# A change to a kernel

A Trainium2 kernel in raw Bass. Each change is traced through the code before it is run; then its result is given, and at the end why.

## The inputs

From the reference program:

~~~python
D_MODEL = 2048
BATCH = 1
SEQ = 256
DEPTH = 1
HEAD_DIM = 128
N_HEADS_DSA = 8
N_HEADS_MOBA = 8
KV_LATENT = 256
IDX_HEADS = 16
IDX_DIM = 64
DSA_TOPK_MAX = 256
MOBA_BLOCK = 256
MOBA_TOPK_MAX = 3
N_MEM = 256
N_HEADS_MEM = 4
D_FF = -(-8 * D_MODEL // (3 * 256)) * 256
ATTN_Q_BLOCK = 128
MOBA_Q_BLOCK = 64
DSA_WIDTH = N_HEADS_DSA * HEAD_DIM
MOBA_WIDTH = N_HEADS_MOBA * HEAD_DIM
MEM_WIDTH = N_HEADS_MEM * HEAD_DIM
SPLIT_SIZES = (DSA_WIDTH, KV_LATENT, IDX_HEADS * IDX_DIM, IDX_DIM, IDX_HEADS,
               MOBA_WIDTH, MOBA_WIDTH, MOBA_WIDTH, D_MODEL, D_MODEL)
IN_WIDTH = sum(SPLIT_SIZES)
ALPHA = (2.0 * DEPTH) ** 0.25
BETA = (8.0 * DEPTH) ** -0.25
LN_EPS = 1e-5
CHUNK = 64
Q_BLOCK = 128
N_HEADS = 4
BRANCH_W = N_HEADS * HEAD_DIM
N_BRANCH = 3
LEFT_CHUNKS = 8
BAND = (LEFT_CHUNKS + 1) * CHUNK
MAX_REL = 128
N_REL = 2 * MAX_REL + 1
QKVG_COLS = N_BRANCH * 4 * BRANCH_W
IN_COLS = QKVG_COLS + N_HEADS + N_BRANCH * D_MODEL
EPS = 1e-6
NEG = -1e30
def setup_inputs(seed=0):
    out = dict(first_inputs(seed))
    for name, value in second_inputs(seed + 1).items():
        if name != "x":
            out[name + "_2"] = value
    return out
def setup_inputs(seed=0):
    import zlib
    import numpy as np
    out = dict(_drawn_inputs(seed))
    spreads = {}
    factors = {'b_gate': 8.0,
     'kv_norm_g': 8.0,
     'idx_k_norm_g': 8.0,
     'idx_k_norm_b': 8.0,
     'norm_g_2': 7.067,
     'b_f_2': 64.0,
     'b_gate_2': 8.0,
     'qk_norm_g_2': 8.0}
    for name, (base, spread) in spreads.items():
        noise = np.random.default_rng([zlib.crc32(name.encode()), seed]).standard_normal(out[name].shape)
        drawn = base * np.exp(spread * noise) if base else spread * noise
        out[name] = __import__('jax').numpy.asarray(drawn.astype(out[name].dtype))
    for name, factor in factors.items():
        out[name] = (out[name] * factor).astype(out[name].dtype)
    return out
~~~

## The kernel

This version passes the check below. Parts that the changes do not touch are left out, as marked.

~~~python
from contextlib import ExitStack, contextmanager
import concourse.bass as bass
from concourse import mybir
F32 = mybir.dt.float32
F32R = mybir.dt.float32r
ACT = mybir.ActivationFunctionType
ALU = mybir.AluOpType
AX = mybir.AxisListType
ds = bass.ds
P = 128
S = 256
R = S // P
D = 2048
KT = D // P
HD = 128
NB = 512
GK = 2
# ... lines 18 to 26 left out
ALPHA = 2.0 ** 0.25
# ... lines 28 to 46 left out
LN_FILL = (3, 6, 3, 4, 5)
# ... lines 48 to 63 left out
class Counts:
# ... lines 65 to 67 left out
    def value(self, name, back=0):
        fixed = self.base.get(name, 0) + self.local.get(name, 0) - back
        if self.loop_at is None:
            return fixed
        i, key = self.loop_at
        step = self.per.get((key, name), 0)
        assert fixed > 0 or step == 0 or self.per.get("counting"), (key, name, fixed)
        return fixed + i * step if step else fixed
    def next(self, name, n=1):
        self.local[name] = self.local.get(name, 0) + n
        return self.value(name)
    def mark(self, mark, name):
        self.per[("mark", mark)] = self.value(name)
    def at(self, mark):
        return self.per.get(("mark", mark), 1)
# ... lines 83 to 100 left out
def two_blocks(nc, a, out, per):
    ctx = ExitStack()
    with ctx:
        def sb(name, shape, dt=F32):
            return ctx.enter_context(nc.sbuf_tensor("b_" + name, shape, dt))
        sems = {}
        def sem(name):
            if name not in sems:
                sems[name] = ctx.enter_context(nc.semaphore("s_" + name))
            return sems[name]
# ... lines 111 to 113 left out
        x_hi = sb("x_hi", [P, KT, S], F32R)
        x_lo = sb("x_lo", [P, KT, S], F32R)
        vec_a = sb("vec_a", [P, D])
        vec_b = sb("vec_b", [P, D])
        ident = sb("ident", [P, P])
# ... lines 119 to 122 left out
        nat = sb("nat", [P, R, NB])
# ... lines 124 to 136 left out
        stats = sb("stats", [P, R, 4, 6])
        mv = sb("mv", [P, R, 2])
        sd = sb("sd", [P, R * 4])
        rstd = sb("rstd", [P, R * 4])
# ... lines 141 to 143 left out
        mem_max = sb("mem_max", [P, H_MEM, R])
        mem_sum = sb("mem_sum", [P, H_MEM, R])
# ... lines 146 to 152 stand in the diff
        (qi_st, relu_s, score, lat_nat, lat_t, kidx2, kidx_t, w_uk_st, bias_d, bias_m, w_idx, kv_g,
         ik_g, ik_b) = shared(
# ... lines 155 to 175 left out
        g_col = sb("g_col", [P, KT], F32)
# ... lines 177 to 185 left out
        x_res = sb("x_res", [P, R, D])
# ... lines 187 to 198 left out
        ps = ctx.enter_context(nc.psum_tensor("b_ps", [P, 8, NB], F32))
        ACC, TP, SC, AUX, PT, OT = 0, 2, 4, 5, 6, 7
        MEM_SC, MEM_PT = (SC, AUX, PT, OT), (TP, TP + 1, SC, AUX)
# ... lines 202 to 207 stand in the diff
            return x.rearrange("p a n -> p (a n)")
        def width(g):
            return FIRST_W if isinstance(g, int) and 1 <= g // (KT // GK) < 2 else NB
        @block.sync
        def _(sp):
# ... lines 213 to 229 left out
            def x_chunk(n):
                cols = slice(n * NB, (n + 1) * NB)
# ... lines 232 to 296 left out
        def _(pool):
            c = Counts("pool", per)
            def load(dst, src, name, **how):
                pool.dma_start(dst, src, **how).then_inc(sem(name), 16)
            def rows(v):
                return v.partition_broadcast(P)
            pool.memset(ident[:, :], 0.0).then_inc(sem("pool_step"), 1)
            pool.wait_ge(sem("pool_step"), c.next("pool_step"))
            pool.affine_select(out=ident[:, :], in_=ident[:, :], compare_op=ALU.not_equal, fill=1.0,
                               base=0, pattern=[[-1, P]], channel_multiplier=1).then_inc(sem("ident"), 1)
# ... lines 307 to 309 left out
            pool.memset(ones[:, :], 1.0).then_inc(sem("pool_step"), 1)
            pool.wait_ge(sem("pool_step"), c.next("pool_step"))
            pool.memset(causal[:, :], 0.0).then_inc(sem("pool_step"), 1)
            pool.wait_ge(sem("pool_step"), c.next("pool_step"))
            pool.memset(strict_t[:, :], 0.0).then_inc(sem("pool_step"), 1)
            pool.wait_ge(sem("pool_step"), c.next("pool_step"))
            pool.memset(lower[:, :], 1.0).then_inc(sem("pool_step"), 1)
            pool.wait_ge(sem("pool_step"), c.next("pool_step"))
            pool.iota(bias_m[:, 0:P], pattern=[[1, P]], base=0, channel_multiplier=-1,
                      allow_small_or_imprecise_dtypes=True).then_inc(sem("pool_step"), 1)
            pool.wait_ge(sem("pool_step"), c.next("pool_step"))
            pool.iota(bias_m[:, P:CW], pattern=[[1, S]], base=-P, channel_multiplier=-1,
                      allow_small_or_imprecise_dtypes=True).then_inc(sem("pool_step"), 1)
            pool.wait_ge(sem("pool_step"), c.next("pool_step"))
# ... lines 324 to 326 left out
                    .then_inc(sem("pool_step"), 1)
                pool.wait_ge(sem("pool_step"), c.next("pool_step"))
                pool.affine_select(out=bias_m[:, lo:hi], in_=bias_m[:, lo:hi], compare_op=ALU.is_ge,
                                   fill=NEG, base=t * P, pattern=[[-1, hi - lo]], channel_multiplier=1)\
                    .then_inc(sem("pool_step"), 1)
                pool.wait_ge(sem("pool_step"), c.next("pool_step"))
# ... lines 333 to 335 left out
                    .then_inc(sem("pool_step"), 1)
                pool.wait_ge(sem("pool_step"), c.next("pool_step"))
            pool.affine_select(out=lower[:, :], in_=lower[:, :], compare_op=ALU.is_ge, fill=0.0,
                               base=0, pattern=[[-1, P]], channel_multiplier=1).then_inc(sem("pool_step"), 1)
            pool.wait_ge(sem("pool_step"), c.next("pool_step"))
            pool.memset(score[:, :], 0.0).then_inc(sem("const"), 1)
            side = S - 1 - MAX_REL
            row = gate_b[0:H_B2, 0, 0:2 * S - 1]
# ... lines 344 to 346 left out
                pool.tensor_copy(edge, row[:, at:at + 1].to_broadcast([H_B2, side])).then_inc(sem("pool_step"), 1)
                pool.wait_ge(sem("pool_step"), c.next("pool_step"))
            load(ext, row, "ext")
            pool.wait_ge(sem("tp_free"), c.at("q_idx"))
# ... lines 351 to 367 left out
            def stage_heads(name, n, q_src, v_src):
                with c.loop(pool, name, n) as i:
                    pool.wait_ge(sem("s_done"), i + c.at(name + "s"))
                    pool.tensor_copy(q_st[:, :], flat(q_src[:, ds(i, 1), :])).then_inc(sem("q_staged"), 1)
                    pool.wait_ge(sem("o_done"), i + c.at(name + "o"))
                    pool.tensor_copy(v_st[:, :, :], v_src[:, :, ds(i * HD, HD)]).then_inc(sem("v_staged"), 1)
            def merge(name, merged, gate, tiles):
                with c.loop(pool, name, D // NB) as i:
                    cols = ds(i * NB, NB)
                    for r in range(R):
                        pool.wait_ge(sem(f"tile_out{r}"), i + tiles + 1)
# ... lines 379 to 382 left out
            pool.wait_ge(sem("s_done"), H_MOBA + c.at("mobas"))
# ... lines 384 to 386 left out
            pool.wait_ge(sem("tile_out1"), c.at("merged"))
            load(vec_a[:, :], rows(a["ln_g"][0, :]), "vec")
            load(vec_b[:, :], rows(a["ln_b"][0, :]), "vec")
            pool.wait_ge(sem("tp_free"), c.at("fed"))
# ... lines 391 to 396 stand in the diff
            load(wf[:, :, :], a["w_in_2"][:, C_F:C_F + H_B2].rearrange("(t p) n -> p t n", p=P), "small2")
            pool.memset(upto[:, :, :], 1.0).then_inc(sem("pool_step"), 1)
            pool.wait_ge(sem("pool_step"), c.next("pool_step"))
            for t in range(R):
# ... lines 401 to 427 stand in the diff
            load(vec_a[:, :], rows(a["b_gate_2"][0, 0:D]), "vec")
            pool.wait_ge(sem("ext"), 32)
            for n in range(3):
                pool.wait_ge(sem("tp_free"), c.at(f"q2_{n}"))
                pool.wait_ge(sem("tile_out1"), c.at(f"v2_{n}"))
                stage_heads(f"branch{n}", H_B2, q2_t if n < 2 else k2_t, v2)
                if n < 2:
                    pool.wait_ge(sem("tile_out1"), c.at(f"gates2_{n}"))
                    load(vec_a[:, :], rows(a["b_gate_2"][0, (n + 1) * D:(n + 2) * D]), "vec")
                if n == 0:
                    pool.wait_ge(sem("s_read"), c.at("forget"))
                    pool.wait_ge(sem("tile_out1"), c.at("ups0") + 4)
# ... lines 440 to 449 left out
        def _(pe):
            c = Counts("pe", per)
            mm, T = nc.tensor.matmul, nc.tensor.transpose
# ... lines 453 to 509 left out
                pe.wait_ge(sem("tp_free"), c.value("tp_free"))
# ... lines 511 to 516 left out
                            ins.then_inc(sem("tp_done"), 1)
# ... lines 518 to 523 left out
            def feed_batch(src, t):
                for kk in range(2):
                    for r in range(R):
                        ins = T(ps[:, TP + t % 2, kk * S + r * P:kk * S + (r + 1) * P],
                                src[:, r, (2 * t + kk) * P:(2 * t + kk + 1) * P], ident[:, :])
                ins.then_inc(sem("tp_done"), 1)
                c.next("tp_free")
            def keep_warm(n):
                for _ in range(n):
                    T(ps[:, OT, 0:P], ident[:, :], ident[:, :])
            def feed_weights(src, ready, **how):
                pe.wait_ge(sem("tp_free"), c.value("tp_free"))
# ... lines 536 to 542 left out
                def before(j):
                    issued = min(j + 2, KT // 2)
                    pe.wait_ge(sem("tp_free"), c.value("tp_free", issued - j - 1))
                def after(j):
                    if j + 2 < KT // 2:
                        ready(j + 2)
                        feed_batch(src, j + 2)
# ... lines 550 to 588 stand in the diff
                for r in range(R):
                    c.next(f"tile_out{r}")
# ... lines 591 to 605 left out
            def weigh(bank, col, v0, v1):
                mm(ps[:, bank, col:col + S], v0, probs_t[:, 0:S], start=True, stop=False)
                return mm(ps[:, bank, col + P:col + S], v1, probs_t[:, S:CW], start=False, stop=True)
# ... lines 609 to 616 left out
            pe.wait_ge(sem("ident"), 1)
# ... lines 618 to 632 left out
                pe.wait_ge(sem("tp_free"), c.value("tp_free"))
# ... lines 634 to 636 left out
                T(ps[:, TP, S:S + P], kidx2[:, 0, :], ident[:, :]).then_inc(sem("tp_done"), 1)
# ... lines 638 to 641 left out
                ins.then_inc(sem("tp_done"), 1)
# ... lines 643 to 725 left out
                pe.wait_ge(sem("tp_free"), c.value("tp_free", 0 if t == 0 else 1))
# ... lines 727 to 736 left out
            def fed_by(batches):
                def before(j):
                    issued = KT // 2 - len([q for q in batches if q >= j])
                    pe.wait_ge(sem("tp_free"), c.value("tp_free", issued - j - 1))
# ... lines 741 to 751 left out
                        feed_one(mem_nat, batches[j])
                return hook
# ... lines 754 to 760 stand in the diff
                        chunk_of(batches[j])
                        feed_one(x_res, batches[j])
# ... lines 763 to 766 left out
            weights(before=lambda j: pe.wait_ge(sem("tp_free"), x_fed + j + 1), hook=feed_x(FED_X[1]))
# ... lines 768 to 784 left out
                    pe.wait_ge(sem("tp_free"), c.value("tp_free"))
# ... lines 786 to 829 left out
                        pe.wait_ge(sem("tp_free"), c.value("tp_free"))
# ... lines 831 to 884 left out
                pe.wait_ge(sem("tp_free"), c.value("tp_free"))
# ... lines 886 to 925 left out
        def _(act):
            c = Counts("act", per)
            def split():
                g = c.value("hi")
                if isinstance(g, int) and g >= N_GROUPS:
                    return
                slot = (c.base.get("hi", 0) + c.local.get("hi", 0)) % SLOTS
                parts = 2 if isinstance(g, int) and (width(g) == FIRST_W or G_UV <= g < G_UV + H_DSA * HD // NB) else 1
                act.wait_ge(sem(f"landed{slot}"), c.next(f"landed{slot}", 16 * parts))
                used = c.value("hi", SLOTS - 1)
                if some(used):
                    act.wait_ge(sem("w_used"), used)
                n = width(g)
                act.activation(w_hi[:, slot, :, 0:n], stage[:, slot, :, 0:n], ACT.Copy)\
                   .then_inc(sem("hi"), 1)
                c.next("hi")
# ... lines 942 to 958 left out
                        act.wait_ge(sem("tp_done"), c.value("tp_done"))
# ... lines 960 to 968 left out
            def hi_batch(dst, t, scale=None):
                act.wait_ge(sem("tp_done"), c.next("tp_done"))
                if scale is None:
                    ins = act.activation(dst, ps[:, TP + t % 2, :].rearrange("p (k s) -> p k s", k=2), ACT.Copy)
                else:
                    for k in range(2):
                        ins = act.activation(dst[:, k, :], ps[:, TP + t % 2, k * S:(k + 1) * S], ACT.Identity,
                                             scale=scale[:, 2 * t + k:2 * t + k + 1])
                ins.then_inc(sem("hi_t"), 1)
# ... lines 978 to 980 left out
            def hi_rows(t, r, scale=None):
                act.wait_ge(sem("tp_done"), c.next("tp_done"))
# ... lines 983 to 985 left out
                if scale is None:
                    ins = act.activation(dst, src, ACT.Copy)
                else:
                    for k in range(2):
# ... lines 990 to 1007 stand in the diff
                act.wait_ge(sem("var"), c.next("var"))
                act.activation(x, x, ACT.Sqrt).then_inc(sem("root"), 1)
            def exps():
                act.wait_ge(sem("nmax"), c.next("nmax"))
                c.next("s_read")
                for t, (lo, hi) in enumerate(TILE_COLS):
                    ins = act.activation(logits[:, 0, lo:hi], logits[:, 0, lo:hi], ACT.Exp,
                                         bias=nmax[:, t:t + 1], accum_out=rsum[:, t:t + 1])
                ins.then_inc(sem("exp_done"), 1)
            def probs_out(used):
                act.wait_ge(sem("t_done"), c.next("t_done"))
                act.wait_ge(sem(used), c.value(used))
                act.activation(probs_t[:, 0:CW], ps[:, PT, 0:CW], ACT.Copy).then_inc(sem("pt_ready"), 1)
            def out_hi(dst):
                act.wait_ge(sem("o_done"), c.next("o_done"))
                act.activation(dst, ps[:, OT, 0:S], ACT.Copy).then_inc(sem("oh_done"), 1)
# ... lines 1024 to 1152 left out
            def mem_exps(h):
                act.wait_ge(sem("nmax"), c.next("nmax"))
                for r in range(R):
                    ins = act.activation(mem_exp[h][:, r * S:(r + 1) * S],
                                         ps[:, MEM_SC[h], r * S:(r + 1) * S], ACT.Exp, scale=SCALE,
                                         bias=mem_max[:, h, r:r + 1], accum_out=mem_sum[:, h, r:r + 1])
# ... lines 1159 to 1184 left out
            for b in range(4):
                weights(kts=4)
# ... lines 1187 to 1193 stand in the diff
                weights()
                skip_block()
            def product_hi(i):
                hi_part(lambda t: ff_h[:, ds(i * 4 + 2 * t, 2), :], 2)
            for f0, nf in FFN_PARTS:
# ... lines 1199 to 1203 left out
                if nf == 4:
                    with c.loop(act, f"ffn_out{f0}", 3):
                        weights(kts=4 * nf)
                        skip_block()
                else:
# ... lines 1209 to 1224 stand in the diff
                    ins = act.activation(logits[:, r, :], x_res[:, r, n * NB:(n + 1) * NB], ACT.Square,
                                         accum_out=ssq[:, r * 4 + n:r * 4 + n + 1])
                    ins.then_inc(sem("squares"), 1)
                    act.wait_ge(sem("squares"), c.next("squares"))
            def log1p_exp(x, src, count):
                act.wait_ge(sem(count), c.next(count))
                act.activation(x, src, ACT.Abs).then_inc(sem("act_step"), 1)
                act.wait_ge(sem("act_step"), c.next("act_step"))
                act.activation(x, x, ACT.Exp, scale=-1.0).then_inc(sem("act_step"), 1)
                act.wait_ge(sem("act_step"), c.next("act_step"))
                act.activation(x, x, ACT.Ln, bias=1.0).then_inc(sem("ln_done"), 1)
            for n in range(3):
                def q_norm(j):
# ... lines 1238 to 1244 stand in the diff
                    weights()
                to_nat(ACT.Identity, rms)
                c.next("tp_done", 2)
# ... lines 1248 to 1306 left out
        def _(dve):
            c = Counts("dve", per)
            def split():
                g = c.value("lo_done")
                if isinstance(g, int) and g >= N_GROUPS:
                    return
                slot = (c.base.get("lo_done", 0) + c.local.get("lo_done", 0)) % SLOTS
                dve.wait_ge(sem("hi"), c.next("hi"))
                n = width(g)
                dve.tensor_tensor(w_lo[:, slot, :, 0:n], stage[:, slot, :, 0:n],
                                  w_hi[:, slot, :, 0:n].bitcast(F32), ALU.subtract).then_inc(sem("lo_done"), 1)
                c.next("lo_done")
# ... lines 1319 to 1337 left out
                    dve.wait_ge(sem("tp_done"), c.next("tp_done"))
# ... lines 1339 to 1343 left out
                    ins.then_inc(sem("tp_free"), 1)
                    c.next("tp_free")
            def lo_batch(hi, lo, t, scale=None):
                dve.wait_ge(sem("hi_t"), c.next("hi_t"))
                if scale is None:
                    ins = dve.tensor_tensor(lo, ps[:, TP + t % 2, :].rearrange("p (k s) -> p k s", k=2),
                                            hi.bitcast(F32), ALU.subtract)
                else:
                    for k in range(2):
                        ins = dve.scalar_tensor_tensor(
                            out=lo[:, k, :], in0=ps[:, TP + t % 2, k * S:(k + 1) * S],
                            scalar=scale[:, 2 * t + k:2 * t + k + 1], in1=hi[:, k, :].bitcast(F32),
                            op0=ALU.mult, op1=ALU.subtract)
                ins.then_inc(sem("tp_free"), 1)
                c.next("tp_done")
                c.next("tp_free")
# ... lines 1360 to 1363 left out
                dve.wait_ge(sem("hi_t"), c.next("hi_t"))
# ... lines 1365 to 1374 left out
                ins.then_inc(sem("tp_free"), 1)
# ... lines 1376 to 1380 left out
                dve.reciprocal(rstd[:, 0:n], sd[:, 0:n]).then_inc(sem("dve_step"), 1)
                dve.wait_ge(sem("dve_step"), c.next("dve_step"))
# ... lines 1383 to 1390 left out
                ins.then_inc(sem("dve_step"), 1)
                dve.wait_ge(sem("dve_step"), c.next("dve_step"))
# ... lines 1393 to 1395 left out
                dve.reciprocal(rinv[:, :], rsum[:, :]).then_inc(sem("dve_step"), 1)
                dve.wait_ge(sem("dve_step"), c.next("dve_step"))
# ... lines 1398 to 1407 left out
            def gates_in(gate, vec, i, by=None):
                for r in range(R):
                    tile_done(r)
                    out_, bias = gate[:, r, ds(i * NB, NB)], vec[:, ds(i * NB, NB)]
# ... lines 1412 to 1416 left out
                    ins.then_inc(sem(f"tile_out{r}"), 1)
# ... lines 1418 to 1420 left out
            def gated_at(gate, merged, cols, add):
                dve.wait_ge(sem("gate_ready"), c.next("gate_ready"))
                for r in range(R):
                    tile_done(r)
                    dst = gate if add else merged
                    dve.tensor_tensor(dst[:, r, cols], ps[:, ACC + r, :], gate[:, r, cols], ALU.mult)\
                       .then_inc(sem(f"tile_out{r}"), 1)
                    c.next(f"tile_out{r}")
            def residual(i, alpha, stat, rows=range(R)):
                cols = ds(i * NB, NB)
                for r in rows:
                    tile_done(r)
                    x = x_res[:, r, cols]
                    dve.scalar_tensor_tensor(out=x, in0=x, scalar=alpha, in1=ps[:, ACC + r, :],
# ... lines 1435 to 1443 stand in the diff
                    dve.scalar_tensor_tensor(out=x, in0=x, scalar=mv[:, r, 0:1], in1=vec_a[:, cols],
                                             op0=ALU.subtract, op1=ALU.mult).then_inc(sem("dve_step"), 1)
                    c.next("dve_step")
            def rescale(cols, rows=range(R)):
                for r in rows:
                    x = x_res[:, r, cols]
                    dve.wait_ge(sem("dve_step"), c.value("dve_step", rows[-1] - r))
                    ins = dve.scalar_tensor_tensor(out=x, in0=x, scalar=rstd[:, r:r + 1], in1=vec_b[:, cols],
# ... lines 1452 to 1491 stand in the diff
                        split()
                    c.next("w_used")
                    if 1 < j < KT // GK - 2:
                        lo_batch(x_hi[:, 2 * j + 4:2 * j + 6, :], x_lo[:, 2 * j + 4:2 * j + 6, :], j + 2, scale)
            def norm_root(vecs):
                for r in range(R):
                    dve.bn_aggr(mv[:, r, :], flat(stats[:, r, :, :])).then_inc(sem("dve_step"), 1)
                    dve.wait_ge(sem("dve_step"), c.next("dve_step"))
                dve.wait_ge(sem("vec"), vecs)
# ... lines 1501 to 1504 left out
                dve.reciprocal(rstd[:, 0:R], sd[:, 0:R]).then_inc(sem("norm_ready"), 1)
                dve.wait_ge(sem("norm_ready"), c.next("norm_ready"))
                rescale(slice(0, NB // 2)).then_inc(sem("chunk"), 1)
            def norm_chunk(n):
                cols = slice(NB // 2, NB) if n == 0 else slice(NB, 2 * NB)
                centre(cols)
                rescale(cols).then_inc(sem("chunk"), 1)
# ... lines 1512 to 1537 left out
                dve.reciprocal(rstd[:, 0:n], sd[:, 0:n]).then_inc(sem("dve_step"), 1)
                dve.wait_ge(sem("dve_step"), c.next("dve_step"))
# ... lines 1540 to 1542 left out
                    dve.bn_stats(stats[:, r, 0, :], kidx2[:, r, 0:IDX_D]).then_inc(sem("dve_step"), 1)
                    dve.wait_ge(sem("dve_step"), c.next("dve_step"))
                    dve.bn_aggr(mv[:, r, :], stats[:, r, 0, :]).then_inc(sem("dve_step"), 1)
                    dve.wait_ge(sem("dve_step"), c.next("dve_step"))
# ... lines 1547 to 1550 left out
                        .then_inc(sem("dve_step"), 1)
                    dve.wait_ge(sem("dve_step"), c.next("dve_step"))
                    dve.tensor_reduce(ssq[:, r:r + 1], aux_a[:, 0:LAT], AX.X, ALU.add).then_inc(sem("dve_step"), 1)
                    dve.wait_ge(sem("dve_step"), c.next("dve_step"))
# ... lines 1555 to 1561 left out
                                             op0=ALU.subtract, op1=ALU.mult).then_inc(sem("dve_step"), 1)
                    dve.wait_ge(sem("dve_step"), c.next("dve_step"))
                    dve.scalar_tensor_tensor(out=x, in0=x, scalar=rstd[:, r:r + 1], in1=ik_b[:, :],
                                             op0=ALU.mult, op1=ALU.add).then_inc(sem("dve_step"), 1)
                    dve.wait_ge(sem("dve_step"), c.next("dve_step"))
# ... lines 1567 to 1598 left out
                dve.wait_ge(sem("tp_done"), c.next("tp_done"))
                dve.tensor_copy(kidx_t[:, :], ps[:, TP, 0:S]).then_inc(sem("tp_free"), 1)
                dve.wait_ge(sem("tp_done"), c.next("tp_done"))
                dve.tensor_copy(lat_t[:, :, :], ps[:, TP + 1, :].rearrange("p (k s) -> p k s", k=2))\
                   .then_inc(sem("tp_free"), 1)
# ... lines 1604 to 1771 left out
            for b in range(4):
                weights(kts=4)
                if b < 3:
# ... lines 1775 to 1781 stand in the diff
                weights()
                for r in range(R):
                    tile_done(r)
                    dve.wait_ge(sem(f"tile_out{r}"), c.value(f"tile_out{r}"))
                    if r == 0:
                        dve.wait_ge(sem("tp_done"), c.value("tp_done"))
                    dve.tensor_tensor(nat[:, r, :], ps[:, ACC + r, :], silu_g[:, r, :], ALU.mult)\
                       .then_inc(sem(f"tile_out{r}"), 1)
# ... lines 1790 to 1793 left out
            for f0, nf in FFN_PARTS:
                hidden(feeding=f0 == 0)
                with c.loop(dve, f"ffn_in{f0}", nf - 1) as i:
                    hidden(hook=lambda j: product_lo(i) if j == 0 else None)
# ... lines 1798 to 1803 stand in the diff
                        weights(kts=4 * nf)
                        residual(i + 1, alpha, stat)
                else:
                    for b in range(1, 4):
                        weights(kts=4 * nf)
# ... lines 1809 to 1815 stand in the diff
            def head_norm(j):
                if n == 2 or j != 0:
                    return
                for r in range(R):
                    dve.wait_ge(sem(f"tile_out{r}"), c.value(f"tile_out{r}"))
                    dve.tensor_tensor(aux_b[:, :], nat[:, r, :], nat[:, r, :], ALU.mult).then_inc(sem("dve_step"), 1)
# ... lines 1822 to 1827 left out
                for r in range(R):
                    x = nat[:, r, :].rearrange("p (h d) -> p h d", h=4)
                    by = rstd[:, r * 4:(r + 1) * 4].unsqueeze(2).to_broadcast([P, 4, HD])
                    ins = dve.tensor_tensor(x, x, by, ALU.mult)
# ... lines 1832 to 1838 stand in the diff
                       .then_inc(sem("dve_step"), 1)
                    dve.wait_ge(sem("dve_step"), c.next("dve_step"))
                    dve.tensor_scalar(rms[:, :], mv[:, :, 0], 1.0 / D, EPS, ALU.mult, ALU.add)\
                       .then_inc(sem("var"), 1)
                    dve.wait_ge(sem("root"), c.next("root"))
                    dve.reciprocal(rms[:, :], rms[:, :]).then_inc(sem("rms_ready"), 1)
# ... lines 1845 to 2023 left out
~~~

## The check

Each version is built for the chip and then run in the instruction-level simulator with its race detector on. The run must end, and the outputs must be finite and agree with the reference within bounds. A version can fail by a data race, a semaphore race, a deadlock, NaN or inf, wrong values, a read of memory that it has not written, or a refusal by the build. The simulator fills memory that was never written with NaN and refuses most reads of bytes that still belong to an earlier tile.

## Change 1, to the kernel above

~~~diff
--- before.py
+++ after.py
@@ -146,7 +146,10 @@
         mem_inv = sb("mem_inv", [P, H_MEM, R])
         rsum = sb("rsum", [P, R])
         rinv = sb("rinv", [P, R])
-        sb("align", [P, 112])
+        shift = sb("shift", [P, R])
+        ln_gc = sb("ln_gc", [P, 2, KT])
+        ln_bc = sb("ln_bc", [P, 2, KT])
+        sb("align", [P, 112 - R - 4 * KT])
         def shared(*shapes):
             with ExitStack() as own:
                 return [own.enter_context(nc.sbuf_tensor("b_" + n, s, t)) for n, s, t in shapes]
@@ -202,6 +205,10 @@
         mem_exp = (logits[:, 0, :], logits[:, 1, :], nat[:, 0, :], nat[:, 1, :])
         mem_pt = (probs_t[:, :], aux_a[:, :], aux_b[:, :], silu_g[:, 0, :])
         mem_out = [ps[:, bank, 0:S] for bank in (PT, OT, TP, TP + 1)]
+        def bank_of(t, normed):
+            return (SC, PT)[t - 2] if normed and t in (2, 3) else TP + t % 2
+        def columns(t):
+            return [slice(2 * t + k, 2 * t + k + 1) for k in range(2)]
         ext = nc.dram_tensor("rel_ext", [H_B2, 2 * S - 1], F32).ap()
         block = ctx.enter_context(nc.Block())
         def flat(x):
@@ -391,6 +398,11 @@
             load(mem_nat[:, :, :], a["mem"].rearrange("(r p) n -> p r n", p=P), "mem")
             load(g_col[:, :], a["norm_g"].rearrange("(t p) -> p t", p=P), "small2",
                  allow_slow_non_contiguous=True)
+            for m in (1, 2):
+                load(ln_gc[:, m - 1, :], a["ln_g"][m, :].rearrange("(t p) -> p t", p=P), "small2",
+                     allow_slow_non_contiguous=True)
+                load(ln_bc[:, m - 1, :], a["ln_b"][m, :].rearrange("(t p) -> p t", p=P), "small2",
+                     allow_slow_non_contiguous=True)
             load(qk_g[:, :], a["qk_norm_g"].rearrange("n p -> p n"), "small2",
                  allow_slow_non_contiguous=True)
             load(bf_v[:, :], rows(a["b_f"]), "small2")
@@ -401,27 +413,46 @@
                 pool.affine_select(out=upto[:, t, :], in_=upto[:, t, :], compare_op=ALU.is_ge, fill=0.0,
                                    base=-t * P, pattern=[[1, S]], channel_multiplier=-1).then_inc(sem("pool_step"), 1)
                 pool.wait_ge(sem("pool_step"), c.next("pool_step"))
+            pool.wait_ge(sem("small2"), 128)
+            for v in (ln_gc, ln_bc):
+                pool.tensor_tensor(v[:, 1, :], v[:, 1, :], g_col[:, :], ALU.mult).then_inc(sem("ln_cols"), 1)
+            def centre_scale(n, r):
+                x = x_res[:, r, n * NB:(n + 1) * NB]
+                pool.tensor_scalar(x, x, mv[:, r, 0:1], rstd[:, r:r + 1], ALU.subtract, ALU.mult)\
+                    .then_inc(sem("pool_step"), 1)
+                c.next("pool_step")
+            def weigh(n, r):
+                cols = slice(n * NB, (n + 1) * NB)
+                x = x_res[:, r, cols]
+                pool.tensor_tensor(x, x, vec_a[:, cols], ALU.mult).then_inc(sem("pool_step"), 1)
+                pool.wait_ge(sem("pool_step"), c.next("pool_step"))
+                return pool.tensor_tensor(x, x, vec_b[:, cols], ALU.add)
             for m in range(3):
-                pool.wait_ge(sem("norm_ready"), m + 1)
-                for n in (2, 3):
-                    cols = slice(n * NB, (n + 1) * NB)
+                if m == 0:
+                    pool.wait_ge(sem("norm_ready"), 1)
+                    for n in (2, 3):
+                        for r in range(R):
+                            centre_scale(n, r)
+                        for r in range(R):
+                            pool.wait_ge(sem("pool_step"), c.value("pool_step"))
+                            ins = weigh(n, r)
+                        ins.then_inc(sem("late_chunk"), 1)
+                    pool.wait_ge(sem("chunk"), 3)
+                else:
+                    pool.wait_ge(sem("norm_ready"), 2 * m)
+                    for n in (2, 3):
+                        centre_scale(n, 0)
+                    for n in (2, 3):
+                        pool.wait_ge(sem("pool_step"), c.value("pool_step"))
+                        weigh(n, 0)
+                        pool.wait_ge(sem("scaled"), 3 * m - 3 + n)
+                        weigh(n, 1).then_inc(sem("late_chunk"), 1)
+                    pool.wait_ge(sem("tp_done"), c.at(f"turned{m}"))
                     for r in range(R):
-                        x = x_res[:, r, cols]
-                        pool.tensor_scalar(x, x, mv[:, r, 0:1], rstd[:, r:r + 1], ALU.subtract, ALU.mult)\
-                            .then_inc(sem("pool_step"), 1)
-                        c.next("pool_step")
-                    for r in range(R):
-                        x = x_res[:, r, cols]
-                        pool.wait_ge(sem("pool_step"), c.value("pool_step", 1))
-                        pool.tensor_tensor(x, x, vec_a[:, cols], ALU.mult).then_inc(sem("pool_step"), 1)
-                        c.next("pool_step")
-                    for r in range(R):
-                        x = x_res[:, r, cols]
-                        pool.wait_ge(sem("pool_step"), c.value("pool_step", 1 - r))
-                        ins = pool.tensor_tensor(x, x, vec_b[:, cols], ALU.add)
+                        ins = weigh(1, r)
                     ins.then_inc(sem("late_chunk"), 1)
-                pool.wait_ge(sem("chunk"), 3 * (m + 1))
-                pool.wait_ge(sem("late_chunk"), 2 * (m + 1))
+                    pool.wait_ge(sem("chunk"), 3 + 4 * m)
+                pool.wait_ge(sem("late_chunk"), (2, 5, 8)[m])
                 if m < 2:
                     load(vec_a[:, :], rows(a["ln_g"][m + 1, :]), "vec")
                     load(vec_b[:, :], rows(a["ln_b"][m + 1, :]), "vec")
@@ -550,39 +581,44 @@
                     if last:
                         last(j)
                 weights(before=before, hook=after, **how)
-            def normed(m):
+            def first_normed():
                 def by_chunk(t):
                     if t < 3:
-                        pe.wait_ge(sem("chunk"), 3 * m + t + 1)
+                        pe.wait_ge(sem("chunk"), t + 1)
                     elif t in (4, 6):
-                        pe.wait_ge(sem("late_chunk"), 2 * m + t // 2 - 1)
+                        pe.wait_ge(sem("late_chunk"), t // 2 - 1)
                 return by_chunk
             def feed_normed(m, hook=None):
-                chunk_of = normed(m)
                 fed = c.value("tp_free")
                 pe.wait_ge(sem("tp_free"), fed)
+                def turn_rows(t, r):
+                    for kk in range(2):
+                        ins = T(ps[:, bank_of(t, True), kk * S + r * P:kk * S + (r + 1) * P],
+                                x_res[:, r, (2 * t + kk) * P:(2 * t + kk + 1) * P], ident[:, :])
+                    return ins
                 def rows_ready(r, i):
                     if i == 0:
                         keep_warm(LN_FILL[2 * r])
-                        pe.wait_ge(sem("chunk"), 3 * m + r + 1)
                         for t in range(2):
-                            for kk in range(2):
-                                ins = T(ps[:, TP + t, kk * S + r * P:kk * S + (r + 1) * P],
-                                        x_res[:, r, (2 * t + kk) * P:(2 * t + kk + 1) * P], ident[:, :])
-                            ins.then_inc(sem("tp_done"), 1)
+                            pe.wait_ge(sem("chunk"), 4 * m + 2 * r + t)
+                            turn_rows(t, r).then_inc(sem("tp_done"), 1)
                         c.next("tp_free", 2)
+                        if r == 1:
+                            pe.wait_ge(sem("scaled"), 3 * m - 2)
+                            for t in (2, 3):
+                                for row in range(R):
+                                    ins = turn_rows(t, row)
+                                ins.then_inc(sem("tp_done"), 1)
+                            c.next("tp_free", 2)
                         keep_warm(LN_FILL[2 * r + 1])
                     pe.wait_ge(sem("tp_free"), fed + 2 * r + i + 1)
                 two_groups(0, True, False, x_hi, x_lo, ready=rows_ready)
-                for t in (2, 3):
-                    chunk_of(t)
-                    feed_batch(x_res, t)
-                keep_warm(LN_FILL[4])
                 for j in range(2, KT // GK):
                     pe.wait_ge(sem("tp_free"), fed + 4 + j - 1)
                     group(j * GK, False, j == KT // GK - 1, x_hi, x_lo)
                     if j + 2 < KT // GK:
-                        chunk_of(j + 2)
+                        if j % 2 == 0:
+                            pe.wait_ge(sem("late_chunk"), 3 * m - 1 + j // 2)
                         feed_batch(x_res, j + 2)
                     if hook:
                         hook(j)
@@ -754,7 +790,7 @@
             for b in range(2):
                 weights(hook=feed_mem(FED_MEM[b]))
             x_fed = c.value("tp_free")
-            chunk_of = normed(0)
+            chunk_of = first_normed()
             def feed_x(batches):
                 def hook(j):
                     if j in batches:
@@ -990,18 +1026,43 @@
                         ins = act.activation(dst[:, k, :], src[:, k, :], ACT.Identity,
                                              scale=scale[:, 2 * t + k:2 * t + k + 1])
                 ins.then_inc(sem("hi_t"), 1)
-            def feed_normed(scale=None, hook=None):
+            def feed_normed(m, scale=None, hook=None):
+                def scaled(n, r):
+                    x = x_res[:, r, n * NB:(n + 1) * NB]
+                    return act.activation(x, x, ACT.Identity, bias=shift[:, r:r + 1], scale=rstd[:, r:r + 1])
                 for r in range(R):
                     root(sd[:, r:r + 1])
+                    if r == 1:
+                        scaled(1, 0)
+                        act.wait_ge(sem("norm_ready"), 1 + 2 * m)
+                        scaled(1, 1).then_inc(sem("scaled"), 1)
+                    else:
+                        act.wait_ge(sem("norm_ready"), 2 * m)
                     for t in range(2):
                         hi_rows(t, r, scale)
-                    split()
+                    if r == 0:
+                        split()
+                act.wait_ge(sem("ln_cols"), 2)
+                for t in (2, 3):
+                    act.wait_ge(sem("tp_done"), c.next("tp_done"))
+                    for k, at in enumerate(columns(t)):
+                        act.activation(nat[:, t - 2, k * S:(k + 1) * S], ps[:, bank_of(t, True), k * S:(k + 1) * S],
+                                       ACT.Identity, bias=ln_bc[:, m - 1, at], scale=ln_gc[:, m - 1, at])                            .then_inc(sem("act_step"), 1)
+                        c.next("act_step")
+                    act.wait_ge(sem("act_step"), c.value("act_step"))
+                    act.activation(x_hi[:, 2 * t:2 * t + 2, :], nat[:, t - 2, :].rearrange("p (k s) -> p k s", k=2),
+                                   ACT.Copy).then_inc(sem("hi_t"), 1)
+                    if t == 2:
+                        scaled(2, 1).then_inc(sem("scaled"), 1)
+                c.mark(f"turned{m}", "tp_done")
+                split()
+                scaled(3, 1).then_inc(sem("scaled"), 1)
                 for j in range(KT // GK):
                     if 0 < j < KT // GK - 1:
                         split()
                     c.next("w_used")
-                    for t in (2, 3) if j == 0 else (j + 2,) if 1 < j < KT // GK - 2 else ():
-                        hi_batch(x_hi[:, 2 * t:2 * t + 2, :], t, scale)
+                    if 1 < j < KT // GK - 2:
+                        hi_batch(x_hi[:, 2 * j + 4:2 * j + 6, :], j + 2, scale)
                     if hook:
                         hook(j)
             def root(x):
@@ -1187,7 +1248,7 @@
                 skip_block()
             def hidden(feeding=False, hook=None):
                 if feeding:
-                    feed_normed()
+                    feed_normed(1)
                 else:
                     weights(hook=hook)
                 evac(lambda r: silu_g[:, r, :], ACT.Silu, nat_free=False)
@@ -1209,16 +1270,16 @@
                     for b in range(3):
                         weights(kts=4 * nf)
                         skip_block()
-            act.wait_ge(sem("small2"), 64)
+            act.wait_ge(sem("small2"), 128)
             act.activation(wf2[:, :, 0:H_B2], wf[:, :, :], ACT.Copy).then_inc(sem("wf_hi"), 1)
             def squares(j):
                 if j % 2 == 0:
                     return
-                n = j // 2
-                if n < 2:
-                    act.wait_ge(sem("chunk"), 3 * 2 + n + 2)
-                else:
-                    act.wait_ge(sem("late_chunk"), 2 * 2 + n - 1)
+                n = (0, 2, 3, 1)[j // 2]
+                if n == 0:
+                    act.wait_ge(sem("chunk"), 11)
+                else:
+                    act.wait_ge(sem("late_chunk"), 5 + j // 2)
                 if n == 0:
                     act.wait_ge(sem("t_done"), c.value("t_done"))
                 for r in range(R):
@@ -1238,7 +1299,7 @@
                     if n < 2 and j == 0:
                         root(sd[:, :])
                 if n == 0:
-                    feed_normed(g_col, squares)
+                    feed_normed(2, g_col, squares)
                     root(rms[:, :])
                     act.wait_ge(sem("rms_ready"), 1)
                 else:
@@ -1435,9 +1496,12 @@
                                              op0=ALU.mult, op1=ALU.add).then_inc(sem(f"tile_out{r}"), 1)
                     c.next(f"tile_out{r}")
                     if stat:
-                        dve.wait_ge(sem(f"tile_out{r}"), c.value(f"tile_out{r}"))
-                        dve.bn_stats(flat(stats[:, r, ds(i, 1), :]), x_res[:, r, cols]).then_inc(sem("dve_step"), 1)
-                        dve.wait_ge(sem("dve_step"), c.next("dve_step"))
+                        statistics(i, r)
+            def statistics(i, r):
+                cols = ds(i * NB, NB)
+                dve.wait_ge(sem(f"tile_out{r}"), c.value(f"tile_out{r}"))
+                dve.bn_stats(flat(stats[:, r, ds(i, 1), :]), x_res[:, r, cols]).then_inc(sem("dve_step"), 1)
+                dve.wait_ge(sem("dve_step"), c.next("dve_step"))
             def centre(cols, rows=range(R)):
                 for r in rows:
                     x = x_res[:, r, cols]
@@ -1452,40 +1516,44 @@
                                                    op0=ALU.mult, op1=ALU.add)
                 return ins
             def rows_normed(r, vecs):
-                cols = slice(0, NB)
                 dve.bn_aggr(mv[:, r, :], flat(stats[:, r, :, :])).then_inc(sem("dve_step"), 1)
                 dve.wait_ge(sem("dve_step"), c.next("dve_step"))
                 dve.tensor_scalar(sd[:, r:r + 1], mv[:, r, 1:2], 1.0, LN_EPS, ALU.mult, ALU.add)\
                     .then_inc(sem("var"), 1)
                 if r == 0:
                     dve.wait_ge(sem("vec"), vecs)
-                centre(cols, (r,))
+                centre(slice(0, NB), (r,))
                 dve.wait_ge(sem("root"), c.next("root"))
-                done = "dve_step" if r == 0 else "norm_ready"
-                dve.reciprocal(rstd[:, r:r + 1], sd[:, r:r + 1]).then_inc(sem(done), 1)
-                dve.wait_ge(sem(done), c.next(done))
-                if r == 1:
-                    dve.wait_ge(sem("dve_step"), c.value("dve_step"))
-                x = x_res[:, r, cols]
-                dve.scalar_tensor_tensor(out=x, in0=x, scalar=rstd[:, r:r + 1], in1=vec_b[:, cols],
-                                         op0=ALU.mult, op1=ALU.add).then_inc(sem("chunk"), 1)
-            def norm_and_feed(i, alpha, vecs, scale=None):
+                dve.reciprocal(rstd[:, r:r + 1], sd[:, r:r + 1]).then_inc(sem("dve_step"), 1)
+                dve.wait_ge(sem("dve_step"), c.next("dve_step"))
+                dve.tensor_scalar(shift[:, r:r + 1], mv[:, r, 0:1], rstd[:, r:r + 1], -1.0, ALU.mult, ALU.mult)\
+                    .then_inc(sem("norm_ready"), 1)
+                c.next("norm_ready")
+                for h in range(2):
+                    cols = slice(h * NB // 2, (h + 1) * NB // 2)
+                    x = x_res[:, r, cols]
+                    dve.scalar_tensor_tensor(out=x, in0=x, scalar=rstd[:, r:r + 1], in1=vec_b[:, cols],
+                                             op0=ALU.mult, op1=ALU.add).then_inc(sem("chunk"), 1)
+            def scaled_batch(t):
+                dve.wait_ge(sem("hi_t"), c.next("hi_t"))
+                dve.tensor_tensor(x_lo[:, 2 * t:2 * t + 2, :], nat[:, t - 2, :].rearrange("p (k s) -> p k s", k=2),
+                                  x_hi[:, 2 * t:2 * t + 2, :].bitcast(F32), ALU.subtract)\
+                    .then_inc(sem("tp_free"), 1)
+                c.next("tp_done")
+                c.next("tp_free")
+            def norm_and_feed(m, i, alpha, vecs, scale=None):
                 residual(i, alpha, True, (0,))
                 rows_normed(0, vecs)
-                residual(i, alpha, True, (1,))
+                residual(i, alpha, False, (1,))
                 for t in range(2):
                     lo_rows(t, 0, scale)
+                statistics(i, 1)
                 rows_normed(1, vecs)
-                second = slice(NB, 2 * NB)
-                centre(second, (0,))
-                rescale(second, (0,))
                 for t in range(2):
                     lo_rows(t, 1, scale)
-                centre(second, (1,))
-                rescale(second, (1,)).then_inc(sem("chunk"), 1)
                 split()
                 for t in (2, 3):
-                    lo_batch(x_hi[:, 2 * t:2 * t + 2, :], x_lo[:, 2 * t:2 * t + 2, :], t, scale)
+                    scaled_batch(t)
                 split()
                 for j in range(KT // GK):
                     if 0 < j < KT // GK - 1:
@@ -1775,7 +1843,7 @@
                     residual(b, ALPHA, True)
             def hidden(feeding=False, hook=None):
                 if feeding:
-                    norm_and_feed(3, ALPHA, 96)
+                    norm_and_feed(1, 3, ALPHA, 96)
                 else:
                     weights(hook=hook)
                 skip_block()
@@ -1798,6 +1866,8 @@
                 alpha = ALPHA if f0 == 0 else 1.0
                 stat = f0 == FFN_PARTS[-1][0]
                 weights(kts=4 * nf, hook=lambda j: product_lo(nf - 1) if j == 0 else None)
+                if f0 == 0:
+                    dve.wait_ge(sem("late_chunk"), 5)
                 residual(0, alpha, stat)
                 if nf == 4:
                     with c.loop(dve, f"ffn_out{f0}", 3) as i:
@@ -1809,7 +1879,7 @@
                         if b < 3:
                             residual(b, alpha, stat)
             def forget_weights():
-                dve.wait_ge(sem("small2"), 64)
+                dve.wait_ge(sem("small2"), 128)
                 dve.wait_ge(sem("wf_hi"), 1)
                 dve.tensor_tensor(wf2[:, :, H_B2:], wf[:, :, :], wf2[:, :, 0:H_B2].bitcast(F32), ALU.subtract)\
                    .then_inc(sem("wf_split"), 1)
@@ -1832,7 +1902,7 @@
                 ins.then_inc(sem("nat_ready"), 1)
             for n in range(3):
                 if n == 0:
-                    norm_and_feed(3, 1.0, 128, g_col)
+                    norm_and_feed(2, 3, 1.0, 128, g_col)
                     forget_weights()
                     dve.wait_ge(sem("squares"), 8)
                     dve.tensor_reduce(mv[:, :, 0], ssq[:, :].rearrange("p (r n) -> p r n", r=R), AX.X, ALU.add)\
~~~

### Trace

1. Hunks in order.
 - SBUF: `shift`, `ln_gc` and `ln_bc` are carved from `align`. Helpers `bank_of` and `columns` are added.
 - Pool: four more `small2` loads, a fold of `g_col` into index 1 of the new columns, and a rewritten normalising loop for m=0 and m=1,2.
 - PE: `first_normed`; `feed_normed` sends t=2,3 to banks SC and PT.
 - ACT: `scaled` writes x_res in place, t=2,3 go through `nat`, and `turned{m}` is marked.
 - ACT waits: `small2` 128, and `squares` in order 0,2,3,1.
 - DVE: `statistics` split out, `rows_normed` writes `shift`, `scaled_batch` is added, and there is a `late_chunk` wait before the first FFN residual.

2. Space. `shift` has 2 floats per partition, `ln_gc` 2*16=32 and `ln_bc` 32, so 66. `align` shrinks from 112 to 112-2-64=46. The sum is unchanged.

3. `small2`. The printed loads are g_col, qk_g, bf_v and wf, 4*16=64, plus four new ones, giving 128. Is any load issued after Pool's own wait? wf is loaded before `upto`, ahead of `pool.wait_ge(sem("small2"), 128)`. Both printed consumer waits move to 128. ACT takes `ln_cols` 2 before reading either index, and Pool's wait precedes those increments, so the DMA writes are ordered too. Left-out lines cannot be checked for a stale 64.

4. `chunk`. m=0 leaves 3. Each later m adds two per row: 4,5 and 6,7 for m=1, then 8,9 and 10,11. PE waits for `4*m + 2*r + t`: 4,5,6,7, then 8 to 11. Tile t=0 reads columns 0:256 and t=1 reads 256:512, the same halves DVE writes. Pool waits for 3+4m = 7 and 11; `squares` waits for 11. These agree.

5. `norm_ready`. m=0 gives 1, and the two shift writes give 2,3 and then 4,5. ACT waits for 2m and 1+2m; Pool waits for 2m and touches row 0 only. Does `scaled(1, 0)` have its shift? It stands after the 2m wait. Does row 1 get overwritten before its statistics? `statistics(i, 1)` ends with a `dve_step` wait before `rows_normed(1)`, whose shift precedes 1+2m. Closed.

6. `scaled` and `late_chunk`. ACT makes three `scaled` increments per m: column block 1, then row 1 of blocks 2 and 3. PE waits for 3m-2 = 1, 4. Pool waits for 3m-3+n = 2,3, then 5,6. `late_chunk` runs 1,2 for m=0, 3,4,5 for blocks 2,3,1, then 6,7,8. PE at j=2 waits for 3m=3 before t=4 (column 1024) and at j=4 for 4 before t=6 (column 1536). At m=2 these are 6 and 7. `squares` at j=3,5,7 waits for 6,7,8 for n=2,3,1. Exact.

7. DVE arithmetic. `centre` increments `dve_step` and so does the reciprocal; the next wait covers both, so `rstd` is complete before it serves as scalar. The Trainium skill says a same-engine read of a fresh `[P,1]` scalar needs a semaphore on VectorE, and one is there. Shift is mean*rstd*(-1), and `Identity` gives x*rstd + shift, which is correct. In transposed space each column is a partition, so `ln_gc[:, m-1, at]` and `ln_bc` are per-partition operands. For m=2, (x*g+b)*g_col = x*(g*g_col)+b*g_col, matching Pool's fold of index 1.

8. x_res block 1. Pool weighs it in place while PE must transpose the unweighed values. Can Pool run first? `pool.wait_ge(sem("tp_done"), c.at(f"turned{m}"))` uses ACT's count after four row batches and t=2,3. PE increments `tp_done` four times, then twice, before any later batch, so the mark is the t=3 transpose. ACT's writes of block 1 finished before `scaled` 3m-2, and Pool has already waited for 3m. The mark is outside runtime loops, so it is an integer.

9. PSUM. t=0,1 use TP and TP+1; t=2 uses SC and t=3 uses PT. Does PE write a bank in use? Row 1 goes into TP after `fed+2`, when row 0 has been drained. ACT reads SC only after the t=2 increment, while PE is on PT; DVE no longer reads those banks. t=4 goes to TP at j=2 after `fed+5`, past the four row releases; t=6 waits for `fed+7`, which includes t=4. PE counts 2+2+2+4=10 for `tp_free`; DVE increments 4+2+4=10.

10. `nat`. ACT writes each half, waits for `act_step` over both instructions, and copies to x_hi; DVE waits for `hi_t` before subtracting. Earlier readers of nat at m=1 and m=2 are the PE transposes feeding the last output product; `root` waits for `var`, which follows that product's tile. Later writers, DVE's product and `to_nat`, come after ACC tiles that themselves waited for `tp_free` from `scaled_batch`. No unordered pair.

11. Deadlock. ACT does root 1, `scaled` block 1, row batches, t=2,3, `split()`, `scaled(3, 1)`. The split may need `w_used` from PE. PE's first two groups need only `fed+4`, the DVE row-1 low parts, which ACT has already fed. PE's added `scaled` wait is satisfied before ACT's row-1 batches. Pool needs `scaled` 3m only for block 3, and PE asks for that block at j=4. Split counts stay at two before the j loop on both engines. No cycle.

12. Pool ordering. Row 0's last add carries no increment; row 1's add does. The skill's page on GPSIMD says each core starts its share of N+1 after its share of N and completion joins all cores, so `late_chunk` covers both. `weigh` waits between multiply and add, and `centre_scale` is waited for by `c.value("pool_step")`.

13. Reuse afterwards. vec_a is reloaded after chunk 7 and late 5, when DVE and Pool have both read it. `residual` after the first FFN part waits for late 5, covering the Pool writes of block 1. `mv[:, :, 0]` is rewritten after `squares` 8, itself after late 8. `shift` and `rstd` at m=2 follow late 5.

14. Forecast. The riskiest new access is Pool's in-place weighing of block 1 against PE's transposes, closed by the `turned{m}` wait. No printed line shows a fault; residual risk is in left-out lines such as another `small2` wait or an early SC/PT user. A pass is expected.

Verdict before the run: it passes the check (chance of passing: 82 in 100).

### Result

The version passed the check. It also gave the right result on a Trainium2 chip.

## Why change 1 passed

A near version failed with a data race:

~~~text
RaceCondition: Single-core race (core 0)
READ(b_x_res) without proper synchronization with prior op WRITE(b_x_res) which is Pool instruction #110, but this READ is only synchronized with Pool instructions through #103.
Prior Instruction I-2200 :  PL TensorTensor wait:S[s_scaled]>=1 out=[dt.float32@b_x_res_set+3072:[[4096, 128], [1, 512]]] in=[dt.float32@b_x_res_set+3072:[[4096, 128], [1, 512]], dt.float32@b_vec_a_set+1024:[[2048, 128], [1, 512]]] op=AluOpType.mult  update:S[s_pool_step]++1
[cut]
~~~

From that version to this one (the hunks that bear on the fault; 4 others are left out):

~~~diff
--- before.py
+++ after.py
@@ -446,5 +446,5 @@
                         pool.wait_ge(sem("pool_step"), c.value("pool_step"))
                         weigh(n, 0)
-                        pool.wait_ge(sem("scaled"), 4 * m - 5 + n)
+                        pool.wait_ge(sem("scaled"), 3 * m - 3 + n)
                         weigh(n, 1).then_inc(sem("late_chunk"), 1)
                     pool.wait_ge(sem("tp_done"), c.at(f"turned{m}"))
@@ -619,5 +619,5 @@
                     if j + 2 < KT // GK:
                         if j % 2 == 0:
-                            pe.wait_ge(sem("late_chunk"), 3 * m - 2 + j // 2)
+                            pe.wait_ge(sem("late_chunk"), 3 * m - 1 + j // 2)
                         feed_batch(x_res, j + 2)
                     if hook:
@@ -1043,12 +1043,16 @@
                     if r == 0:
                         split()
-                scaled(2, 1).then_inc(sem("scaled"), 1)
                 act.wait_ge(sem("ln_cols"), 2)
                 for t in (2, 3):
                     act.wait_ge(sem("tp_done"), c.next("tp_done"))
                     for k, at in enumerate(columns(t)):
-                        ins = act.activation(x_hi[:, 2 * t + k, :], ps[:, bank_of(t, True), k * S:(k + 1) * S],
-                                             ACT.Identity, bias=ln_bc[:, m - 1, at], scale=ln_gc[:, m - 1, at])
-                    ins.then_inc(sem("hi_t"), 1)
+                        act.activation(nat[:, t - 2, k * S:(k + 1) * S], ps[:, bank_of(t, True), k * S:(k + 1) * S],
+                                       ACT.Identity, bias=ln_bc[:, m - 1, at], scale=ln_gc[:, m - 1, at])                            .then_inc(sem("act_step"), 1)
+                        c.next("act_step")
+                    act.wait_ge(sem("act_step"), c.value("act_step"))
+                    act.activation(x_hi[:, 2 * t:2 * t + 2, :], nat[:, t - 2, :].rearrange("p (k s) -> p k s", k=2),
+                                   ACT.Copy).then_inc(sem("hi_t"), 1)
+                    if t == 2:
+                        scaled(2, 1).then_inc(sem("scaled"), 1)
                 c.mark(f"turned{m}", "tp_done")
                 split()
~~~

The easiest place to break is the in-place hand-over of `x_res` block 2, row 1: ACT scales it, Pool weighs it, PE transposes it. In each round ACT's `scaled` increments cover blocks 1, 2 and 3. For m=1, n=2 Pool waits for `3 * m - 3 + n` = 2, which follows `scaled(2, 1)`. PE waits for `3 * m - 1 + j // 2` = 3 at j=2, the first `late_chunk` of that round, since m=0 left 2. For m=2 the values are 5 and 6.

The near version had three `scaled` increments too, but used `4 * m - 5 + n` = 1, the wait printed on I-2200. Offset 3072 is row 1, column 1024. Value 1 proves only block 1, so Pool could write while ACT had yet to read block 2. Its PE wait, `3 * m - 2 + j // 2`, gave 2, already reached in round m=0. The message cuts the reader's name: likely ACT's `scaled(2, 1)`, possibly PE's transpose of t=4.

The deciding rule comes from the code's counts: a threshold must be at least the count after the needed increment. The message confirms the missing order. The Trainium skill's overview says engines run in parallel and synchronise only through semaphores.

The trace in hindsight. The forecast was right. Step 6 decided it: `scaled` thresholds 1,2,3 and 4,5,6, and `late_chunk` 3,4,5 and 6,7,8, each met by its own producer. Step 8 closed the block 1 hand-over through `turned{m}`. Step 10 rested partly on left-out lines for the earlier readers of `nat`. Step 9 did not trace earlier users of SC and PT, and step 3 left other `small2` waits open; the passing run and the right chip result settle these doubts for this version.

To carry over. When an in-place buffer passes between engines in repeated rounds, recompute every threshold for the first round from the producer's increments per round and the count left before it; `4 * m - 5 + n` is right for m=2 but one short for m=1, and `3 * m - 2 + j // 2` is one short in both rounds.
